# A change to a kernel

A Trainium2 kernel in Tile. Each change is traced through the code before it is run; then its result is given, and at the end why.

## The inputs

From the reference program:

~~~python
D_MODEL = 1024
BATCH = 1
SEQ = 1024
DEPTH = 1
DEC_BATCH = 8
DEC_SEQ = 1
PAST_LEN = 8192
PAGE_SIZE = 128
N_HEADS = 8
HEAD_DIM_K = 128
HEAD_DIM_V = 128
QK_DIM = N_HEADS * HEAD_DIM_K
V_DIM = N_HEADS * HEAD_DIM_V
QKV_DIM = 2 * QK_DIM + V_DIM
SHORT_CONV = 4
CHUNK = 64
CONF_DIM = D_MODEL // 2
CONF_CONV = 31
D_FF = 2816
FFN_CONV = 3
IN_COLS = QKV_DIM + V_DIM + 2 * N_HEADS + 2 * CONF_DIM + 2 * D_MODEL
NORM_EPS = 1e-6
kernel_name = "hybrid_gated_deltanet_conformer_convffn_step"
_first_inputs = setup_inputs
_narrow_inputs = setup_inputs
~~~

The reference program's inputs, by name, type and shape:

~~~text
x_prompt: float32 [1, 1024, 1024]
x_sample: float32 [8, 1, 1024]
state_delta: float32 [1, 8, 8, 128, 128]
state_qkv_conv: float32 [1, 8, 3, 3072]
state_conf_conv: float32 [1, 8, 30, 512]
state_ffn_conv: float32 [1, 8, 2, 5632]
norm_mix_w: float32 [1, 1024]
w_in: float32 [1, 1024, 7184]
conv_qkv_w: float32 [1, 4, 3072]
a_log: float32 [1, 8]
dt_bias: float32 [1, 8]
delta_norm_w: float32 [1, 128]
w_o_delta: float32 [1, 1024, 1024]
conf_conv_w: float32 [1, 31, 512]
conf_conv_b: float32 [1, 512]
conf_ln_w: float32 [1, 512]
conf_ln_b: float32 [1, 512]
w_o_conf: float32 [1, 512, 1024]
w_out: float32 [1, 1024, 1024]
norm_ffn_w: float32 [1, 1024]
w_up: float32 [1, 1024, 5632]
ffn_conv_w: float32 [1, 3, 5632]
ffn_conv_b: float32 [1, 5632]
w_down: float32 [1, 2816, 1024]
norm_final_w: float32 [1024]
~~~

## The kernel

This version passes the check below. Parts that the changes do not touch are left out, as marked.

~~~python
from contextlib import ExitStack
import numpy as np
import concourse.bass as bass
import concourse.tile as tile
from concourse import mybir
F32 = mybir.dt.float32
F32R = mybir.dt.float32r
I32 = mybir.dt.int32
AF = mybir.ActivationFunctionType
ALU = mybir.AluOpType
PSUM = bass.MemoryType.PSUM
DRAM = bass.MemoryType.DRAM
P = 128
D = 1024
KT = D // P
T = 1024
NB = 8
NT = T + NB
TH = 344
NTH = 3
NH = 8
NC = T // P
HB = 32
CONF = 512
CI = CONF // P
CW = 31
SC = 4
FF = 2816
NF = FF // P
FW = 3
EPS = 1e-6
MAGIC = 1597463007.0
QS = float(P) ** -0.5
C_ID = 0
C_ONE = 128
# ... lines 36 to 44 left out
IN_SHAPES = dict(
    xT=(KT, P, NT), wq=(NH, P, KT, P), wk=(NH, P, KT, P), wv=(NH, P, KT, P), wz=(NH, P, KT, P),
    wba=(P, KT, P), wa=(CI, P, KT, P), wb=(CI, P, KT, P), wga=(KT, P, KT, P), wgb=(KT, P, KT, P),
    wod=(KT, P, KT, P), woc=(KT, P, CI, P), wout=(KT, P, KT, P), wup=(2 * NF, P, KT, P), wdn=(NF, P, KT, P),
    const=(P, C_ALL), cqw=(P, NH, 3, SC), ccw=(P, CI, CW), ccv=(P, 3, CI), cfw=(P, 2 * NF, FW), cfb=(P, 2 * NF),
    nrm=(P, 3, KT), dnw=(P, 1), bab=(16, 1), alog=(1, NH),
    sqkv=(NH, P, 3, NB, SC), sconf=(CI, P, NB, CW), sffn=(P, 2 * NF, NB, FW), sdel=(NH, P, NB, P),
)
OUT_SHAPES = dict(
    y=(KT, P, NT), dp=(P, NH, P), qp=(P, 24, SC - 1), cp=(P, CI, CW - 1), fp=(P, 2 * NF, FW - 1),
    ds=(NH, P, NB, P), qs=(NH, P, 3, NB, SC), cs=(CI, P, NB, CW), fs=(P, 2 * NF, NB, FW),
)
def body(tc, I, O):
    nc = tc.nc
    top = ExitStack()
    R = dict(reuse_waits="tile")
    def mul(out, a, b):
        nc.vector.tensor_tensor(out=out, in0=a, in1=b, op=ALU.mult)
    def add(out, a, b):
        nc.vector.tensor_tensor(out=out, in0=a, in1=b, op=ALU.add)
    def sub(out, a, b):
        nc.vector.tensor_tensor(out=out, in0=a, in1=b, op=ALU.subtract)
    def stt(out, a, s, b, op0, op1):
        nc.vector.scalar_tensor_tensor(out=out, in0=a, scalar=s, in1=b, op0=op0, op1=op1)
    def split(hi, lo, x):
# ... lines 70 to 75 stand in the diff
        ap = top.enter_context(tc.tile_pool(name="act", bufs=1, side="left", **R))
        mmp = top.enter_context(tc.tile_pool(name="mmp", bufs=3, space=PSUM, **R))
        const = cp.tile([P, C_N], F32, name="const")
        nc.sync.dma_start(const, I["const"][:, 0:C_N])
        ident = const[:, C_ID:C_ID + P]
        ones = const[:, C_ONE:C_ONE + P]
# ... lines 82 to 86 left out
        nc.sync.dma_start(nrm, I["nrm"])
        th = [(t * TH, TH, TH if t < 2 else T - 2 * TH) for t in range(NTH)]
        def rsqrt(out, x, pool, shape, iters=3):
            t = pool.tile(shape, F32, tag="rs_t", name="rs_t")
            nc.vector.tensor_scalar(out=out.bitcast(I32), in0=x.bitcast(I32), scalar1=-0.5, scalar2=MAGIC,
                                    op0=ALU.mult, op1=ALU.add)
            for _ in range(iters):
                mul(t, out, out)
                stt(t, t, -0.5, x, ALU.mult, ALU.mult)
# ... lines 96 to 109 stand in the diff
        wstate = dict(i=0, ready=[], n=len(wlist))
        def load_w(src, pool, htag="whi", ltag="wlo", bufs=3):
            kt = src.shape[1]
            raw = wp.tile([P, kt, P], F32, tag="wraw", name="wraw")
            nc.sync.dma_start(raw, src)
# ... lines 115 to 121 stand in the diff
                wstate["ready"].append(load_w(wlist[wstate["i"]], wp))
                wstate["i"] += 1
            w = wstate["ready"].pop(0)
            if wstate["i"] < wstate["n"]:
# ... lines 126 to 145 stand in the diff
            x = pool.tile([P, nj], F32, tag="nrm_x", name="nrm_x")
            nc.vector.memset(x, 1.0)
# ... lines 148 to 162 stand in the diff
            for t, (t0, n, _) in enumerate(th):
                xt = xp.tile([P, KT, TH], F32, tag="xt", name="xt")
                acc = xp.tile([P, TH], F32, tag="acc", name="acc")
                for k in range(KT):
                    nc.sync.dma_start(xt[:, k, :], I["xT"][k, :, t0:t0 + n])
                    if k == 0:
                        nc.scalar.activation(acc, xt[:, k, :], AF.Square)
                    else:
                        sq = xp.tile([P, TH], F32, tag="sq", name="sq")
                        nc.scalar.activation(sq, xt[:, k, :], AF.Square)
                        add(acc, acc, sq)
                rb = col_rsqrt(xp, lambda: psn.tile([P, 3], F32, tag="nrm_c", name="nrm_c"),
                               lambda: psn.tile([P, TH], F32, tag="nrm_b", name="nrm_b"), acc, TH, 1.0 / D)
                for k in range(KT):
                    stt(xt[:, k, :], xt[:, k, :], nrm[:, 0, k:k + 1], rb, ALU.mult, ALU.mult)
                    split(hhi[t][:, k, :], hlo[t][:, k, :], xt[:, k, :])
        cqw = cp.tile([P, NH, 3, SC], F32, name="cqw")
        ccw = cp.tile([P, CI, CW], F32, name="ccw")
# ... lines 181 to 184 left out
        for tl, nm in ((cqw, "cqw"), (ccw, "ccw"), (ccv, "ccv"), (dnw, "dnw"), (bab, "bab")):
            nc.sync.dma_start(tl, I[nm])
        nc.sync.dma_start(alog, I["alog"].broadcast_to([P, NH]))
        d_gc = dram.tile([2, NH * NC, P], F32, name="d_gc")
        d_dec = dram.tile([2, NB, NH], F32, name="d_dec")
        d_og = dram.tile([2, NH, P, T], F32, name="d_og")
        d_c = dram.tile([CI, P, T], F32, name="d_c")
        d_ga = dram.tile([KT, P, NT], F32, name="d_ga")
# ... lines 193 to 196 left out
        dp = hs.enter_context(tc.tile_pool(name="dp", bufs=1, side="right", **R))
# ... lines 198 to 204 left out
        hp = hstk.enter_context(tc.tile_pool(name="hp", bufs=1, side="right", **R))
        pst = hs.enter_context(tc.tile_pool(name="pst", bufs=2, space=PSUM, **R))
        psc = hs.enter_context(tc.tile_pool(name="psc", bufs=1, space=PSUM, **R))
        qpo = hp.tile([P, 24, SC - 1], F32, name="qpo")
# ... lines 209 to 211 left out
        def trp():
            return pst.tile([P, 512], F32, tag="tr", name="tr")
        NG = NH * NC
        bcol = hp.tile([P, NH, NC], F32, name="bcol")
        gcc = hp.tile([P, NH, NC], F32, name="gcc")
        gam = hp.tile([P, NH, NC], F32, name="gam")
        eg = hp.tile([P, NH, NC], F32, name="eg")
        gl = hp.tile([P, NH, NC], F32, name="gl")
        def tiles3(todo):
            for t in range(NTH):
# ... lines 222 to 225 left out
        def beta_alpha(bas):
            scr = hp.tile([P, T], F32, tag="vs", name="scr")
            used = dict(n=0)
            cum = hp.tile([P, 3, P], F32, tag="kt", name="cum")
            nc.sync.dma_start(cum.rearrange("p a b -> p (a b)"), I["const"][:, C_TRI:C_ALL])
# ... lines 231 to 235 left out
                return v.rearrange("p (c e) -> p c e", e=sh[-1]) if len(sh) > 1 else v
            btp = trp()
            btv = btp[:, 0:144].rearrange("p (c e) -> p c e", e=16)
# ... lines 239 to 244 stand in the diff
            nc.vector.tensor_copy(bt[0:NB, NC, :], btv[0:NB, NC, :])
            sh = [P, NC + 1, NH]
            be, ab, e, s, s2, pl, g = [carve(NC + 1, NH) for _ in range(7)]
# ... lines 248 to 251 left out
            stt(ab, al, -1.0, al, ALU.mult, ALU.max)
            nc.scalar.activation(e, ab, AF.Exp, scale=-1.0)
            nc.vector.tensor_scalar(out=s, in0=e, scalar1=2.0, scalar2=None, op0=ALU.add)
            nc.vector.reciprocal(out=s2, in_=s)
            mul(s, e, s2)
            mul(s2, s, s)
            nc.vector.tensor_scalar(out=pl, in0=s2, scalar1=1.0 / 17, scalar2=None, op0=ALU.mult)
            for d in (15, 13, 11, 9, 7, 5, 3):
                stt(pl, pl, 1.0 / d, s2, ALU.add, ALU.mult)
            stt(pl, pl, 1.0, s, ALU.add, ALU.mult)
            nc.vector.tensor_scalar(out=e, in0=al, scalar1=0.0, scalar2=None, op0=ALU.max)
# ... lines 263 to 268 stand in the diff
                return p_[:, 0:NG].rearrange("p (c h) -> p h c", h=NH)
            nc.vector.tensor_copy(gcc, csum(mid))
            nc.scalar.activation(gam, csum(tri), AF.Exp)
# ... lines 272 to 277 stand in the diff
                gr = carve(P)[0:NG]
                nc.vector.tensor_copy(gr, rp[0:NG, 0:P])
                nc.sync.dma_start(d_gc[i], gr)
            ad = carve(NH)[0:NB]
            nc.scalar.activation(ad, g[0:NB, NC, :], AF.Exp)
            nc.sync.dma_start(d_dec[0], ad)
            nc.sync.dma_start(d_dec[1], be[0:NB, NC, :])
# ... lines 285 to 290 stand in the diff
            w = cqw[:, h, j, :]
            def ev(t, ps, t0, n, npr):
                nc.scalar.copy(raw[:, SC - 1 + t0:SC - 1 + t0 + npr], ps[:, 0:npr])
# ... lines 294 to 304 stand in the diff
                if t == 2:
                    nc.scalar.activation(zdec[:, h, :], ps[:, npr:n], AF.Silu)
            tiles3([(next_w(), ev)])
        def glu_tiles(i, extra=()):
            u = hp.tile([P, CW - 1 + T], F32, tag="u", name="u")
            stc = hp.tile([P, NB, CW], F32, tag="stc", name="stc")
            nc.sync.dma_start(stc, I["sconf"][i])
            nc.gpsimd.memset(u[:, 0:CW - 1], 0.0)
            sbs = {}
            def ev_b(t, ps, t0, n, npr):
                sbs[t] = hp.tile([P, TH], F32, tag="sb", name="sb")
                nc.scalar.activation(sbs[t], ps, AF.Sigmoid)
            def ev_a(t, ps, t0, n, npr):
                mul(u[:, CW - 1 + t0:CW - 1 + t0 + npr], ps[:, 0:npr], sbs[t][:, 0:npr])
                if t == 2:
                    mul(stc[:, :, CW - 1], ps[:, npr:n], sbs[t][:, npr:n])
            tiles3(list(extra) + [(next_w(), ev_b), (next_w(), ev_a)])
            nc.gpsimd.tensor_copy(cpo[:, i, :], u[:, T:T + CW - 1])
            return u, stc
        def conf_conv(i, u, stc):
            nc.sync.dma_start(O["cs"][i], stc)
            acc = hp.tile([P, T], F32, tag="cacc", name="cacc")
# ... lines 327 to 333 stand in the diff
            nc.vector.tensor_scalar(out=cdec[:, i, :], in0=cdec[:, i, :], scalar1=ccv[:, 0, i:i + 1], scalar2=None,
                                    op0=ALU.add)
        CP = NT // 4
        def conf_norm():
            for q in range(4):
                t0 = q * CP
                c = hp.tile([P, CI, CP], F32, tag="u", name="c")
                scr = hp.tile([P, 3, CP], F32, tag="cacc", name="cscr")
                hi = hp.tile([P, CI, CP], F32R, tag="raw", name="chh", bufs=2)
                lo = hp.tile([P, CI, CP], F32R, tag="raw", name="cll", bufs=2)
                s, acc, sq = scr[:, 0], scr[:, 1], scr[:, 2]
                npr = min(CP, T - t0)
                nc.sync.dma_start(c[:, :, 0:npr], d_c[:, :, t0:t0 + npr].rearrange("i p t -> p i t"))
                if npr < CP:
                    nc.vector.tensor_copy(c[:, :, npr:CP], cdec)
# ... lines 349 to 354 stand in the diff
                    sub(c[:, i, :], c[:, i, :], mp[:, 0:CP])
# ... lines 356 to 362 stand in the diff
                    split(hi[:, i, :], lo[:, i, :], c[:, i, :])
                for x, v in enumerate((hi, lo)):
                    nc.sync.dma_start(d_ch[x, :, :, t0:t0 + CP].rearrange("i p t -> p i t"), v.bitcast(F32))
        def gate(dst):
            sg = hp.tile([P, NT], F32, tag="sg", name="sg")
            def ev(t, ps, t0, n, npr):
                nc.scalar.activation(sg[:, t0:t0 + n], ps, AF.Sigmoid)
# ... lines 370 to 401 stand in the diff
                for i in range(4):
                    c = half * 4 + i
                    nc.tensor.matmul(gv[:, i, :], kT[:, cs[c]], kT[:, cs[c]], start=True, stop=True)
# ... lines 405 to 410 stand in the diff
            ab = hp.tile([P, HB, HB], F32, tag="ab", name="ab")
            for g in range(4):
                nc.sync.dma_start(ab[HB * g:HB * (g + 1)].rearrange("p i j -> p (i j)"),
# ... lines 414 to 425 stand in the diff
                nc.sync.dma_start(d_x[g::4].rearrange("s b c r -> (b c) s r"), xr[HB * g:HB * (g + 1)])
            dt = hp.tile([P, NC, HB], F32, tag="dt", name="dt")
# ... lines 428 to 444 stand in the diff
                for i in range(4):
# ... lines 446 to 452 stand in the diff
                for half in range(2):
                    g = trp()
                    gv = g.rearrange("p (c i) -> p c i", i=P)
                    for i in range(4):
                        nc.tensor.transpose(gv[:, i, :], src[:, cs[half * 4 + i]], ident)
# ... lines 458 to 463 stand in the diff
            zv = zp[:, 0:256].rearrange("p (c i) -> p c i", i=HB)
# ... lines 465 to 476 stand in the diff
                for e in ev:
# ... lines 478 to 499 stand in the diff
            for c in range(NC):
                if c > 0:
# ... lines 502 to 511 stand in the diff
                if c > 0:
# ... lines 513 to 526 stand in the diff
            mul(x, rqs, rqs)
            stt(x, ms, 1.0 / P, x, ALU.mult, ALU.mult)
# ... lines 529 to 541 stand in the diff
                ol = hp.tile([P, 256], F32R, tag="ol", name="ol")
                sl = slice(256 * qr, 256 * qr + 256)
                stt(og, g, dnw, zT[:, sl], ALU.mult, ALU.mult)
# ... lines 545 to 550 stand in the diff
            nc.sync.dma_start(Sb, I["sdel"][h])
            qd = hp.tile([P, 3, NB], F32, tag="qd", name="qd")
            pr = hp.tile([P, 3, NB, SC], F32, tag="prd", name="prd")
            for j in range(3):
                mul(pr[:, j], sq_[:, j], cqw[:, h, j, :].unsqueeze(1).to_broadcast([P, NB, SC]))
            nc.vector.tensor_reduce(out=qd, in_=pr, op=ALU.add, axis=mybir.AxisListType.X)
            nc.scalar.activation(qd, qd, AF.Silu)
            kq = hp.tile([P, 2, NB], F32, tag="kq", name="kq")
# ... lines 559 to 564 stand in the diff
            nc.vector.tensor_scalar(out=x, in0=ps[:, 0:16], scalar1=EPS, scalar2=None, op0=ALU.add)
            rsqrt(r, x, hp, [P, 16])
            mul(kq[:, 0], qd[:, 1, :], r[:, NB:16])
# ... lines 568 to 573 stand in the diff
            for b in range(NB):
                nc.tensor.matmul(up[:, b, :], Sb[:, b, :], kq[:, :, b], start=True, stop=True)
            vn = hp.tile([P, NB], F32, tag="vnd", name="vnd")
            t2 = hp.tile([P, NB], F32, tag="t2d", name="t2d")
            mul(vn, up[:, :, 0], adec[:, :, h])
            sub(vn, qd[:, 2, :], vn)
            mul(vn, vn, bdec[:, :, h])
# ... lines 581 to 586 stand in the diff
            nc.scalar.copy(vr, vp[0:NB, 0:P])
            nc.sync.dma_start(d_vn[h], vr)
# ... lines 589 to 601 stand in the diff
            r2 = hp.tile([P, NH, NB], F32, name="r2")
            nc.vector.tensor_scalar(out=x2, in0=ps3[:, 0:64], scalar1=1.0 / P, scalar2=EPS, op0=ALU.mult, op1=ALU.add)
# ... lines 604 to 656 stand in the diff
        chi = ogp.tile([P, CI, NT], F32R, name="chi")
        clo = ogp.tile([P, CI, NT], F32R, name="clo")
        oghi = ogp.tile([P, NH, NT], F32R, name="oghi")
        oglo = ogp.tile([P, NH, NT], F32R, name="oglo")
        for i, v in enumerate((chi, clo)):
            nc.sync.dma_start(v.bitcast(F32), d_ch[i].rearrange("i p t -> p i t"))
        for i, v in enumerate((oghi, oglo)):
            nc.sync.dma_start(v[:, :, 0:T].bitcast(F32), d_og[i].rearrange("h p t -> p h t"))
        split(oghi[:, :, T:NT], oglo[:, :, T:NT], ogd)
        def orhs(t):
            t0 = t * TH
            return (lambda k: oghi[:, k, t0:t0 + TH]), (lambda k: oglo[:, k, t0:t0 + TH])
        def crhs(t):
            t0 = t * TH
            return (lambda k: chi[:, k, t0:t0 + TH]), (lambda k: clo[:, k, t0:t0 + TH])
        mhi = [ap.tile([P, KT, TH], F32R, tag=f"ahi{t}", name=f"mhi{t}") for t in range(NTH)]
        mlo = [ap.tile([P, KT, TH], F32R, tag=f"alo{t}", name=f"mlo{t}") for t in range(NTH)]
        for m in range(KT):
            wc, wd_ = next_w(), next_w()
            for t, (t0, n, npr) in enumerate(th):
                sg = ogp.tile([P, TH], F32, tag="sgb", name="sgb", bufs=2)
                nc.sync.dma_start(sg, d_gb[m, :, t0:t0 + n])
                sa = ogp.tile([P, TH], F32, tag="sga", name="sga", bufs=2)
                nc.sync.dma_start(sa, d_ga[m, :, t0:t0 + n])
                ps = mmtile()
                gemm(ps, wc, crhs(t), CI)
                mul(sg, ps, sg)
                ps = mmtile()
                gemm(ps, wd_, orhs(t), KT)
                mul(sa, ps, sa)
                add(sa, sa, sg)
                split(mhi[t][:, m, :], mlo[t][:, m, :], sa)
# ... lines 689 to 691 left out
        rp_ = fst.enter_context(tc.tile_pool(name="res", bufs=1, side="right", **R))
        x1 = [rp_.tile([P, KT, TH], F32, name=f"x1_{t}") for t in range(NTH)]
        nsp = fst.enter_context(tc.tile_pool(name="nsp", bufs=1, side="right", **R))
        mm2 = fst.enter_context(tc.tile_pool(name="mm2", bufs=3, space=PSUM, **R))
        psn2 = fst.enter_context(tc.tile_pool(name="psn2", bufs=1, space=PSUM, **R))
        alt = dict(i=0)
# ... lines 698 to 704 left out
        nacc = [None] * NTH
        def sq_acc(t, src, m, key):
            if m == 0:
                nacc[t] = nsp.tile([P, TH], F32, tag="nacc", name="nacc", bufs=2)
                nc.scalar.activation(nacc[t], src, AF.Square)
            else:
                sq = nsp.tile([P, TH], F32, tag="nsq", name="nsq", bufs=2)
                nc.scalar.activation(sq, src, AF.Square)
                add(nacc[t], nacc[t], sq)
        ost = ExitStack()
        op_ = ost.enter_context(tc.tile_pool(name="op", bufs=2, side="right", **R))
        wo = [None] * KT
        h2hi, h2lo = [None] * NTH, [None] * NTH
        def norm2(t):
            rb = col_rsqrt(nsp, psc_, psb_, nacc[t], TH, 1.0 / D)
            h2hi[t] = ap.tile([P, KT, TH], F32R, tag=f"ahi{t}", name=f"h2hi{t}")
            h2lo[t] = ap.tile([P, KT, TH], F32R, tag=f"alo{t}", name=f"h2lo{t}")
            for k in range(KT):
                hh = nsp.tile([P, TH], F32, tag="hh", name="hh", bufs=2)
                stt(hh, x1[t][:, k, :], nrm[:, 1, k:k + 1], rb, ALU.mult, ALU.mult)
                split(h2hi[t][:, k, :], h2lo[t][:, k, :], hh)
        def load_wo(m):
            wo[m] = load_w(I["wout"][m], wp) if m < 2 else load_w(I["wout"][m], op_, f"oh{m}", f"ol{m}", 1)
        load_wo(0)
        for t, (t0, n, npr) in enumerate(th):
            for m in range(KT):
                if t == 0 and m + 1 < KT:
                    load_wo(m + 1)
                xs = op_.tile([P, TH], F32, tag="xs", name="xs")
                nc.sync.dma_start(xs, I["xT"][m, :, t0:t0 + n])
                ps = mmtile2()
                gemm(ps, wo[m], ((lambda k: mhi[t][:, k, :]), (lambda k: mlo[t][:, k, :])), KT)
                add(x1[t][:, m, :], ps, xs)
# ... lines 738 to 740 left out
        fp_ = fst.enter_context(tc.tile_pool(name="ffn", bufs=1, side="right", **R))
        stf = fp_.tile([P, 2 * NF, NB, FW], F32, name="stf")
        nc.sync.dma_start(stf, I["sffn"])
        cfw = fp_.tile([P, 2 * NF, FW], F32, name="cfw")
        cfb = fp_.tile([P, 2 * NF], F32, name="cfb")
        nc.sync.dma_start(cfw, I["cfw"])
        nc.sync.dma_start(cfb, I["cfb"])
        fpo = fp_.tile([P, 2 * NF, FW - 1], F32, name="fpo")
        G = 2
        ups = [I["wup"][i] for i in range(2 * NF)]
# ... lines 751 to 757 left out
        def up_tile(i, raw, acc):
            get_up(i)
            get_up(i + 1)
            nc.gpsimd.memset(raw[:, 0:FW - 1], 0.0)
            for t, (t0, n, npr) in enumerate(th):
                ps = mmtile2()
                gemm(ps, upw[i], h2rhs(t), KT)
                nc.scalar.copy(raw[:, FW - 1 + t0:FW - 1 + t0 + npr], ps[:, 0:npr])
                nc.scalar.activation(acc[:, t0:t0 + npr], ps[:, 0:npr], AF.Identity, bias=cfb[:, i:i + 1],
                                     scale=cfw[:, i, 2:3])
                if t == 2:
                    nc.scalar.copy(stf[:, i, :, FW - 1], ps[:, npr:n])
            for j in (1, 0):
                stt(acc[:, 0:T], raw[:, j:j + T], cfw[:, i, j:j + 1], acc[:, 0:T], ALU.mult, ALU.add)
# ... lines 772 to 777 left out
        def up_group(g):
            for f in range(G * g, G * g + G):
                raw = fp_.tile([P, FW - 1 + T], F32, tag="rg", name="rg")
# ... lines 781 to 783 left out
                raw = fp_.tile([P, FW - 1 + T], F32, tag="rv", name="rv")
# ... lines 785 to 811 left out
        for t, (t0, n, npr) in enumerate(th):
# ... lines 813 to 815 left out
            rb = col_rsqrt(nsp, psc_, psb_, nacc[t], TH, 1.0 / D)
# ... lines 817 to 875 left out
def _unlayout(r):
# ... lines 877 to 887 left out
    cs = r["cs"].transpose(1, 0, 2, 3)
# ... lines 889 to 908 left out
~~~

## The check

Each version is built for the chip and then run in the instruction-level simulator with its race detector on. The run must end, and the outputs must be finite and agree with the reference within bounds. A version can fail by a data race, a semaphore race, a deadlock, NaN or inf, wrong values, a read of memory that it has not written, or a refusal by the build. The simulator fills memory that was never written with NaN and refuses most reads of bytes that still belong to an earlier tile. Tile gives a tile its slot at its first write; tiles of one tag take their slots in the order in which the code first writes them, while other ready work may be reordered; a deadlock over slots is found when the kernel is built.

## Change 1, to the kernel above

~~~diff
--- before.py
+++ after.py
@@ -70,6 +70,7 @@
         nc.scalar.copy(hi, x)
         sub(lo, x, hi.bitcast(F32))
     with top:
+        top.enter_context(tc.manual_schedule(engines={mybir.EngineType.PE}))
         dram = top.enter_context(tc.tile_pool(name="dram", bufs=1, space=DRAM))
         cp = top.enter_context(tc.tile_pool(name="const", bufs=1, side="left", **R))
         wp = top.enter_context(tc.tile_pool(name="wp", bufs=2, side="left", **R))
@@ -96,14 +97,14 @@
                 stt(out, t, 1.5, out, ALU.add, ALU.mult)
         wlist = [I["wba"]]
         for h in range(NH):
-            if h > 0:
-                wlist.append(I["wz"][h - 1])
             if h % 2 == 0:
                 wlist += [I["wb"][h // 2], I["wa"][h // 2]]
             elif h < NH - 1:
                 wlist += [I["wga"][h - 1], I["wga"][h]]
+            if h > 0:
+                wlist.append(I["wz"][h - 1])
             wlist += [I["wk"][h], I["wq"][h], I["wv"][h]]
-        wlist += [I["wz"][NH - 1], I["wga"][6], I["wga"][7]]
+        wlist += [I["wga"][6], I["wga"][7], I["wz"][NH - 1]]
         wlist += [I["wgb"][m] for m in range(KT)]
         for m in range(KT):
             wlist += [I["woc"][m], I["wod"][m]]
@@ -115,7 +116,8 @@
             hi = pool.tile([P, kt, P], F32R, tag=htag, name="whi", bufs=bufs)
             lo = pool.tile([P, kt, P], F32R, tag=ltag, name="wlo", bufs=bufs)
             with tc.high_priority():
-                split(hi, lo, raw)
+                for k in range(0, kt, 4):
+                    split(hi[:, k:k + 4], lo[:, k:k + 4], raw[:, k:k + 4])
             return hi, lo
         def next_w():
             if not wstate["ready"]:
@@ -126,20 +128,41 @@
                 wstate["ready"].append(load_w(wlist[wstate["i"]], wp))
                 wstate["i"] += 1
             return w
+        bg = []
+        def tick():
+            for job in list(bg):
+                if job["wait"] > 1:
+                    job["wait"] -= 1
+                    continue
+                try:
+                    job["wait"] = next(job["gen"]) or 1
+                except StopIteration:
+                    job["done"] = True
+                    bg.remove(job)
+        def spawn(gen):
+            job = dict(gen=gen, wait=1, done=False)
+            bg.append(job)
+            return job
+        def finish(job):
+            while not job["done"]:
+                tick()
         def gemm(ps, w, rhs, kt, first=True, last=True):
             wh, wl = w
             rh, rl = rhs
+            n = 0
             for k in range(kt):
-                nc.tensor.matmul(ps, wh[:, k, :], rh(k), start=first and k == 0, stop=False)
-                nc.tensor.matmul(ps, wh[:, k, :], rl(k), start=False, stop=False)
-                nc.tensor.matmul(ps, wl[:, k, :], rh(k), start=False, stop=last and k == kt - 1)
+                for lhs, r in ((wh, rh), (wh, rl), (wl, rh)):
+                    nc.tensor.matmul(ps, lhs[:, k, :], r(k), start=first and n == 0, stop=last and n == 3 * kt - 1)
+                    n += 1
+                    if n % 8 == 0:
+                        tick()
         def mmtile():
             return mmp.tile([P, TH], F32, tag="mm", name="mm")
         hhi = [ap.tile([P, KT, TH], F32R, tag=f"ahi{t}", name=f"hhi{t}") for t in range(NTH)]
         hlo = [ap.tile([P, KT, TH], F32R, tag=f"alo{t}", name=f"hlo{t}") for t in range(NTH)]
         def hrhs(t):
             return (lambda k: hhi[t][:, k, :]), (lambda k: hlo[t][:, k, :])
-        def col_rsqrt(pool, ps1, ps2, acc, w, scale):
+        def col_rsqrt_g(pool, ps1, ps2, acc, w, scale):
             nj = -(-w // P)
             ps = ps1()
             r = pool.tile([P, nj], F32, tag="nrm_r", name="nrm_r")
@@ -148,15 +171,25 @@
             for j in range(nj):
                 n = min(P, w - j * P)
                 nc.tensor.matmul(ps[0:n, j:j + 1], acc[:, j * P:j * P + n], ones[:, 0:1], start=True, stop=True)
+            for j in range(nj):
+                n = min(P, w - j * P)
                 nc.vector.tensor_scalar(out=x[0:n, j:j + 1], in0=ps[0:n, j:j + 1], scalar1=scale, scalar2=EPS,
                                         op0=ALU.mult, op1=ALU.add)
             rsqrt(r, x, pool, [P, nj])
+            yield 4
             rb = ps2()
             for j in range(nj):
                 n = min(P, w - j * P)
                 nc.tensor.matmul(rb[:, j * P:j * P + n], r[0:n, j:j + 1].to_broadcast([n, P]), ident[0:n, 0:n],
                                  start=True, stop=True)
             return rb[:, 0:w]
+        def col_rsqrt(*a):
+            g = col_rsqrt_g(*a)
+            while True:
+                try:
+                    next(g)
+                except StopIteration as e:
+                    return e.value
         with ExitStack() as st:
             xp = st.enter_context(tc.tile_pool(name="xp", bufs=2, side="right", **R))
             psn = st.enter_context(tc.tile_pool(name="psn", bufs=1, space=PSUM, **R))
@@ -239,6 +272,7 @@
             for c in range(NC):
                 nc.tensor.transpose(btv[:, c, :], bas[:, c * P:(c + 1) * P], ident[0:16, 0:16])
             nc.tensor.transpose(btv[0:NB, NC, :], bas[:, T:NT], ident[0:16, 0:16])
+            yield 2
             bt = carve(NC + 1, 16)
             nc.vector.memset(bt[:, NC, :], 0.0)
             nc.vector.tensor_copy(bt[:, 0:NC, :], btv[:, 0:NC, :])
@@ -263,6 +297,7 @@
             stt(pl, pl, 2.0, e, ALU.mult, ALU.add)
             stt(g, pl, -1.0, ng.unsqueeze(1).to_broadcast(sh), ALU.mult, ALU.mult)
             gs = g[:, 0:NC, :].rearrange("p c h -> p (c h)")
+            yield 10
             def csum(mat):
                 p_ = trp()
                 nc.tensor.matmul(p_[:, 0:NG], mat, gs, start=True, stop=True)
@@ -272,6 +307,7 @@
             nc.scalar.activation(eg, csum(suf), AF.Exp)
             nc.scalar.activation(gl, csum(ones), AF.Exp)
             nc.vector.tensor_copy(bcol, be[:, 0:NC, :].rearrange("p c h -> p h c"))
+            yield 4
             for i, src in enumerate((gcc, gam)):
                 rp = trp()
                 nc.tensor.transpose(rp[0:NG, 0:P], src.rearrange("p h c -> p (h c)"), ident)
@@ -285,6 +321,7 @@
             for i, dst in enumerate((adec, bdec)):
                 nc.sync.dma_start(dst.rearrange("p a b -> p (a b)"),
                                   d_dec[i:i + 1].rearrange("o a b -> o (a b)").broadcast_to([P, NB * NH]))
+            flags["ba"] = True
         def qkv_tile(h, j, dst, sq):
             raw = hp.tile([P, NT], F32, tag="raw", name="raw", bufs=2)
             nc.gpsimd.memset(raw[:, 0:SC - 1], 0.0)
@@ -294,11 +331,12 @@
                 nc.scalar.activation(dst[:, t0:t0 + npr], ps[:, 0:npr], AF.Copy, scale=w[:, 3:4])
                 if t == 2:
                     nc.scalar.copy(sq[:, j, :, SC - 1], ps[:, npr:n])
+                    nc.gpsimd.tensor_copy(qpo[:, 8 * j + h, :], raw[:, T:T + SC - 1])
+                d = dst[:, t0:t0 + npr]
+                for i in (2, 1, 0):
+                    stt(d, raw[:, t0 + i:t0 + i + npr], w[:, i:i + 1], d, ALU.mult, ALU.add)
+                nc.scalar.activation(d, d, AF.Silu)
             tiles3([(next_w(), ev)])
-            for i in (2, 1, 0):
-                stt(dst, raw[:, i:i + T], w[:, i:i + 1], dst, ALU.mult, ALU.add)
-            nc.gpsimd.tensor_copy(qpo[:, 8 * j + h, :], raw[:, T:T + SC - 1])
-            nc.scalar.activation(dst, dst, AF.Silu)
         def z_tile(h, dst):
             def ev(t, ps, t0, n, npr):
                 nc.scalar.activation(dst[:, t0:t0 + npr], ps[:, 0:npr], AF.Silu)
@@ -327,7 +365,9 @@
             nc.scalar.activation(acc, u[:, CW - 1:CW - 1 + T], AF.Identity, bias=ccv[:, 0, i:i + 1],
                                  scale=ccw[:, i, CW - 1:CW])
             for j in range(CW - 1):
-                stt(acc, u[:, j:j + T], ccw[:, i, j:j + 1], acc, ALU.mult, ALU.add)
+                for o in (0, 512):
+                    stt(acc[:, o:o + 512], u[:, j + o:j + o + 512], ccw[:, i, j:j + 1], acc[:, o:o + 512], ALU.mult, ALU.add)
+                    yield
             nc.sync.dma_start(d_c[i], acc)
             mul(stc, stc, ccw[:, i, :].unsqueeze(1).to_broadcast([P, NB, CW]))
             nc.vector.tensor_reduce(out=cdec[:, i, :], in_=stc, op=ALU.add, axis=mybir.AxisListType.X)
@@ -349,6 +389,7 @@
                 add(s, c[:, 0, :], c[:, 1, :])
                 add(s, s, c[:, 2, :])
                 add(s, s, c[:, 3, :])
+                yield 5
                 mp = trp()
                 nc.tensor.matmul(mp[:, 0:CP], meanm, s, start=True, stop=True)
                 for i in range(CI):
@@ -356,7 +397,8 @@
                     nc.scalar.activation(acc if i == 0 else sq, c[:, i, :], AF.Square)
                     if i:
                         add(acc, acc, sq)
-                rb = col_rsqrt(hp, trp, trp, acc, CP, 1.0 / CONF)
+                yield 5
+                rb = yield from col_rsqrt_g(hp, trp, trp, acc, CP, 1.0 / CONF)
                 for i in range(CI):
                     stt(c[:, i, :], c[:, i, :], ccv[:, 1, i:i + 1], rb, ALU.mult, ALU.mult)
                     nc.scalar.activation(c[:, i, :], c[:, i, :], AF.Silu, bias=ccv[:, 2, i:i + 1])
@@ -370,32 +412,39 @@
             tiles3([(next_w(), ev)])
             nc.sync.dma_start(dst, sg)
         cs = [slice(c * P, (c + 1) * P) for c in range(NC)]
-        def delta_a(h, kT, qT):
+        flags = dict(ba=False)
+        def delta_a(X):
+            h, kT = X["h"], X["kT"]
+            while not flags["ba"]:
+                yield
             d_a = dram.tile([4, NC, HB, HB], F32, tag="d_a", name="d_a", bufs=2)
             d_x = dram.tile([HB, 4, NC, HB], F32, tag="d_x", name="d_x", bufs=2)
-            ssp = trp()
-            for i, src in enumerate((kT, qT)):
-                sq = hp.tile([P, T], F32, tag="ab", name="sq")
-                nc.scalar.activation(sq, src, AF.Square)
-                for c in range(NC):
-                    nc.tensor.matmul(ssp[:, NC * i + c:NC * i + c + 1], sq[:, cs[c]], ones[:, 0:1], start=True, stop=True)
-            ss = hp.tile([P, 16], F32, tag="ss", name="ss")
-            rk = hp.tile([P, 16], F32, tag="rk", name="rk", bufs=2)
-            nc.vector.tensor_scalar(out=ss, in0=ssp[:, 0:16], scalar1=EPS, scalar2=None, op0=ALU.add)
-            rsqrt(rk, ss, hp, [P, 16])
-            sc = hp.tile([P, 4, NC], F32, tag="sc", name="sc", bufs=2)
-            brk, c1, nc1g, rqs = [sc[:, i, :] for i in range(4)]
-            mul(brk, rk[:, 0:NC], bcol[:, h, :])
-            mul(c1, brk, rk[:, 0:NC])
-            stt(nc1g, c1, -1.0, gam[:, h, :], ALU.mult, ALU.mult)
-            nc.vector.tensor_scalar(out=rqs, in0=rk[:, NC:16], scalar1=QS, scalar2=None, op0=ALU.mult)
             gr = hp.tile([P, NC, P], F32, tag="gr", name="gr")
             nc.sync.dma_start(gr.rearrange("p c i -> p (c i)"),
                               d_gc[0, h * NC:(h + 1) * NC].rearrange("c i -> (c i)").unsqueeze(0).broadcast_to([P, T]))
             am = hp.tile([P, NC, P], F32, tag="am", name="am")
+            yield 2
             for c in range(NC):
                 stt(am[:, c, :], gr[:, c, :], gcc[:, h, c:c + 1], M1, ALU.subtract, ALU.max)
+                if c % 2:
+                    yield
             nc.scalar.activation(am, am, AF.Exp, scale=-1.0)
+            sq = hp.tile([P, T], F32, tag="ab", name="sq")
+            nc.scalar.activation(sq, kT, AF.Square)
+            yield 3
+            ssp = trp()
+            for c in range(NC):
+                nc.tensor.matmul(ssp[:, c:c + 1], sq[:, cs[c]], ones[:, 0:1], start=True, stop=True)
+            ss = hp.tile([P, NC], F32, tag="ss", name="ss")
+            rk = hp.tile([P, NC], F32, tag="rk", name="rk")
+            sc = hp.tile([P, 4, NC], F32, tag="sc", name="sc", bufs=2)
+            brk, c1, nc1g, rqs = [sc[:, i, :] for i in range(4)]
+            nc.vector.tensor_scalar(out=ss, in0=ssp[:, 0:NC], scalar1=EPS, scalar2=None, op0=ALU.add)
+            rsqrt(rk, ss, hp, [P, NC])
+            mul(brk, rk, bcol[:, h, :])
+            mul(c1, brk, rk)
+            stt(nc1g, c1, -1.0, gam[:, h, :], ALU.mult, ALU.mult)
+            yield 3
             for half in range(2):
                 g = trp()
                 gv = g.rearrange("p (c i) -> p c i", i=P)
@@ -405,6 +454,7 @@
                 for i in range(4):
                     c = half * 4 + i
                     stt(am[:, c, :], gv[:, i, :], c1[:, c:c + 1], am[:, c, :], ALU.mult, ALU.mult)
+                yield
             for b in range(4):
                 nc.sync.dma_start(d_a[b].rearrange("c i j -> i c j"),
                                   am[HB * b:HB * (b + 1), :, HB * b:HB * (b + 1)])
@@ -414,12 +464,15 @@
                                   d_a.rearrange("b c i j -> (b c) (i j)"))
             xx = hp.tile([P, HB, 8], F32, tag="xx", name="xx")
             nc.gpsimd.tensor_copy(xx.rearrange("p i s -> p (i s)"), X0c)
+            yield 4
             tmp = hp.tile([P, HB, 8], F32, tag="xt", name="xt")
             for j in range(HB - 1):
                 n, s = HB - 1 - j, j // 4 + 1
                 mul(tmp[:, 0:n, 0:s], ab[:, j + 1:HB, j:j + 1].to_broadcast([P, n, s]),
                     xx[:, j:j + 1, 0:s].to_broadcast([P, n, s]))
                 sub(xx[:, j + 1:HB, 0:s], xx[:, j + 1:HB, 0:s], tmp[:, 0:n, 0:s])
+                if j % 2:
+                    yield
             xr = hp.tile([P, 8, HB], F32, tag="xt", name="xr")
             nc.vector.tensor_copy(xr, xx.rearrange("p i s -> p s i"))
             for g in range(4):
@@ -428,17 +481,27 @@
             for b in range(4):
                 nc.sync.dma_start(dt[HB * b:HB * (b + 1)].rearrange("p c r -> p (c r)"),
                                   d_x[:, b].rearrange("i c r -> i (c r)"))
-            return dict(h=h, kT=kT, qT=qT, gr=gr, am=am, dt=dt, d_x=d_x, sc=(brk, c1, nc1g, rqs))
-        def delta_b(X, vT, zT):
-            h, kT, qT, gr, am, dt, d_x = [X[k] for k in ("h", "kT", "qT", "gr", "am", "dt", "d_x")]
+            X.update(gr=gr, am=am, sc=(brk, c1, nc1g, rqs))
+            yield 6
+            X.update(dt=dt, d_x=d_x)
+        def delta_b(X):
+            h, kT, qT, vT = X["h"], X["kT"], X["qT"], X["vT"]
+            while "gr" not in X:
+                yield
+            gr, am = X["gr"], X["am"]
             brk, c1, nc1g, rqs = X["sc"]
             pt = hp.tile([P, NC, P], F32, tag="pt", name="pt")
             for c in range(NC):
                 stt(pt[:, c, :], gr[:, c, :], gcc[:, h, c:c + 1], M2, ALU.subtract, ALU.min)
+                if c % 2:
+                    yield
             nc.scalar.activation(pt, pt, AF.Exp)
             gr2 = hp.tile([P, NC, P], F32, tag="gr", name="gr2")
             nc.sync.dma_start(gr2.rearrange("p c i -> p (c i)"),
                               d_gc[1, h * NC:(h + 1) * NC].rearrange("c i -> (c i)").unsqueeze(0).broadcast_to([P, T]))
+            sq = hp.tile([P, T], F32, tag="oo", name="sq")
+            nc.scalar.activation(sq, qT, AF.Square)
+            yield 2
             for half in range(2):
                 g = trp()
                 gv = g.rearrange("p (c i) -> p c i", i=P)
@@ -446,7 +509,16 @@
                     c = half * 4 + i
                     nc.tensor.matmul(gv[:, i, :], kT[:, cs[c]], qT[:, cs[c]], start=True, stop=True)
                 mul(pt[:, 4 * half:4 * half + 4, :], gv, pt[:, 4 * half:4 * half + 4, :])
+                yield
+            ssp = trp()
+            for c in range(NC):
+                nc.tensor.matmul(ssp[:, c:c + 1], sq[:, cs[c]], ones[:, 0:1], start=True, stop=True)
+            ss = hp.tile([P, NC], F32, tag="ss", name="ss")
+            nc.vector.tensor_scalar(out=ss, in0=ssp[:, 0:NC], scalar1=EPS, scalar2=None, op0=ALU.add)
+            rsqrt(rqs, ss, hp, [P, NC])
+            nc.vector.tensor_scalar(out=rqs, in0=rqs, scalar1=QS, scalar2=None, op0=ALU.mult)
             mul(qT, qT, gr2.rearrange("p c i -> p (c i)"))
+            yield
             kt = hp.tile([P, NC, P], F32, tag="kt", name="kt")
             vs = hp.tile([P, NC, P], F32, tag="vs", name="vs")
             for src, dst, scl in ((vT, vs, brk), (kT, kt, eg[:, h, :])):
@@ -458,6 +530,10 @@
                     for i in range(4):
                         c = half * 4 + i
                         nc.scalar.activation(dst[:, c, :], gv[:, i, :], AF.Copy, scale=scl[:, c:c + 1])
+                    yield 2
+            while "dt" not in X:
+                yield
+            dt, d_x = X["dt"], X["d_x"]
             for b in range(4):
                 nc.sync.dma_start(tt[HB * b:HB * (b + 1), :, HB * b:HB * (b + 1)], d_x[:, b])
             zp = trp()
@@ -465,12 +541,13 @@
             zs = hp.tile([P, NC, HB], F32, tag="zs", name="zs")
             xs = hp.tile([P, NC, HB], F32, tag="xs", name="xs")
             ev, odd = (slice(0, 32), slice(64, 96)), (slice(32, 64), slice(96, 128))
+            nc.vector.transpose(out=xs.rearrange("p c i -> p (c i)"), in_=dt.rearrange("p c i -> p (c i)"))
             for c in range(NC):
                 for e, o in zip(ev, odd):
                     nc.tensor.matmul(zv[e, c, :], am[o, c, e], dt[o, c, :], start=True, stop=True)
-            nc.vector.transpose(out=xs.rearrange("p c i -> p (c i)"), in_=dt.rearrange("p c i -> p (c i)"))
             for e in ev:
                 nc.scalar.activation(zs[e], zv[e], AF.Copy, scale=-1.0)
+            yield 2
             tp_ = trp()
             tv = tp_[:, 0:256].rearrange("p (c i) -> p c i", i=HB)
             for c in range(NC):
@@ -478,22 +555,26 @@
                     nc.tensor.matmul(tv[e, c, :], xs[e, c, :], zs[e, c, :], start=True, stop=True)
             for e, o in zip(ev, odd):
                 nc.scalar.copy(tt[e, :, o], tv[e])
+            yield 2
             t1p = trp()
             t1v = t1p.rearrange("p (c i) -> p c i", i=64)
             z2p = trp()
             z2v = z2p.rearrange("p (c i) -> p c i", i=64)
             for c in range(NC):
                 nc.tensor.transpose(t1v[0:64, c, :], tt[0:64, c, 0:64], ident[0:64, 0:64])
+            for c in range(NC):
                 nc.tensor.matmul(z2v[0:64, c, :], am[64:128, c, 0:64], tt[64:128, c, 64:128], start=True, stop=True)
             t1 = hp.tile([64, NC, 64], F32, tag="zs", name="t1")
             z2 = hp.tile([64, NC, 64], F32, tag="xs", name="z2")
             nc.scalar.copy(t1, t1v[0:64])
             nc.scalar.activation(z2, z2v[0:64], AF.Copy, scale=-1.0)
+            yield 2
             t2p = trp()
             t2v = t2p.rearrange("p (c i) -> p c i", i=64)
             for c in range(NC):
                 nc.tensor.matmul(t2v[0:64, c, :], t1[:, c, :], z2[:, c, :], start=True, stop=True)
             nc.scalar.copy(tt[0:64, :, 64:128], t2v[0:64])
+            yield 2
             S = None
             oo = hp.tile([P, NC, P], F32, tag="oo", name="oo")
             ms = hp.tile([P, NC], F32, tag="ms", name="ms", bufs=2)
@@ -502,10 +583,16 @@
                     pk = psc.tile([P, P], F32, tag="ch", name="pk")
                     nc.tensor.matmul(pk, kT[:, cs[c]], S, start=True, stop=True)
                     stt(vs[:, c, :], pk, nc1g[:, c:c + 1], vs[:, c, :], ALU.mult, ALU.add)
+                    po = psc.tile([P, P], F32, tag="o", name="po")
+                    nc.tensor.matmul(po, qT[:, cs[c]], S, start=True, stop=False)
+                    yield
+                else:
+                    po = psc.tile([P, P], F32, tag="o", name="po")
                 pv = psc.tile([P, P], F32, tag="ch", name="pv")
                 nc.tensor.matmul(pv, tt[:, c, :], vs[:, c, :], start=True, stop=True)
                 vn = hp.tile([P, P], F32, tag="vn", name="vn", bufs=2)
                 nc.scalar.copy(vn, pv)
+                yield
                 psS = psc.tile([P, P], F32, tag="S", name="psS")
                 nc.tensor.matmul(psS, kt[:, c, :], vn, start=True, stop=True)
                 Sn = hp.tile([P, P], F32, tag="S", name="S", bufs=2)
@@ -513,14 +600,12 @@
                     stt(Sn, S, gl[:, h, c:c + 1], psS, ALU.mult, ALU.add)
                 else:
                     nc.vector.tensor_copy(Sn, psS)
-                po = psc.tile([P, P], F32, tag="o", name="po")
-                if c > 0:
-                    nc.tensor.matmul(po, qT[:, cs[c]], S, start=True, stop=False)
                 nc.tensor.matmul(po, pt[:, c, :], vn, start=c == 0, stop=True)
                 S = Sn
                 nc.scalar.copy(oo[:, c, :], po)
                 jk = hp.tile([P, P], F32, tag="jk", name="jk")
                 nc.scalar.activation(jk, po, AF.Square, accum_out=ms[:, c:c + 1])
+                yield
             nc.sync.dma_start(O["dp"][:, h, :], S)
             f = hp.tile([P, NC], F32, tag="f", name="f", bufs=2)
             x = hp.tile([P, NC], F32, tag="fx", name="fx")
@@ -529,13 +614,20 @@
             nc.vector.tensor_scalar(out=x, in0=x, scalar1=EPS, scalar2=None, op0=ALU.add)
             rsqrt(f, x, hp, [P, NC])
             mul(f, f, rqs)
+            yield 4
+            while "zT" not in X:
+                yield
+            zT = X["zT"]
             for qr in range(4):
+                for i in range(2):
+                    c = qr * 2 + i
+                    nc.vector.tensor_scalar(out=oo[:, c, :], in0=oo[:, c, :], scalar1=f[:, c:c + 1], scalar2=None,
+                                            op0=ALU.mult)
+                yield
                 g = trp()[:, 0:256]
                 gv = g.rearrange("p (c i) -> p c i", i=P)
                 for i in range(2):
                     c = qr * 2 + i
-                    nc.vector.tensor_scalar(out=oo[:, c, :], in0=oo[:, c, :], scalar1=f[:, c:c + 1], scalar2=None,
-                                            op0=ALU.mult)
                     nc.tensor.transpose(gv[:, i, :], oo[:, c, :], ident)
                 og = oo[:, 2 * qr:2 * qr + 2, :].rearrange("p c i -> p (c i)")
                 oh = hp.tile([P, 256], F32R, tag="oh", name="oh")
@@ -545,6 +637,7 @@
                 split(oh, ol, og)
                 nc.sync.dma_start(d_og[0, h, :, sl], oh.bitcast(F32))
                 nc.sync.dma_start(d_og[1, h, :, sl], ol.bitcast(F32))
+                yield
         def decode(h, sq_):
             nc.sync.dma_start(O["qs"][h], sq_)
             Sb = hp.tile([P, NB, P], F32, tag="Sb", name="Sb")
@@ -559,6 +652,7 @@
             s2 = hp.tile([P, 2, NB], F32, tag="s2", name="s2")
             r = hp.tile([P, 16], F32, tag="rd", name="rd")
             nc.scalar.activation(s2, qd[:, 0:2, :], AF.Square)
+            yield 3
             ps = trp()
             nc.tensor.matmul(ps[:, 0:16], ones, s2.rearrange("p a b -> p (a b)"), start=True, stop=True)
             x = hp.tile([P, 16], F32, tag="xd", name="xd")
@@ -568,6 +662,7 @@
             stt(kq[:, 1], qd[:, 0, :], QS, r[:, 0:NB], ALU.mult, ALU.mult)
             dk = hp.tile([P, NB], F32, tag="dk", name="dk")
             mul(dk, kq[:, 0], kq[:, 1])
+            yield 4
             ps = trp()
             nc.tensor.matmul(ps[:, 0:NB], ones, dk, start=True, stop=True)
             up = ps[:, 16:32].rearrange("p (b j) -> p b j", j=2)
@@ -581,6 +676,7 @@
             mul(t2, up[:, :, 1], adec[:, :, h])
             mul(od[:, h, :], ps[:, 0:NB], vn)
             add(od[:, h, :], od[:, h, :], t2)
+            yield 3
             vp = trp()
             nc.tensor.transpose(vp[0:NB, 0:P], vn, ident)
             vr = hp.tile([NB, P], F32, tag="vr", name="vr")
@@ -589,13 +685,16 @@
             vb = hp.tile([P, NB, P], F32, tag="vb", name="vb")
             nc.sync.dma_start(vb.rearrange("p h v -> p (h v)"),
                               d_vn[h].rearrange("h v -> (h v)").unsqueeze(0).broadcast_to([P, NB * P]))
+            yield 6
             for b in range(NB):
+                yield
                 nc.scalar.activation(vb[:, b, :], vb[:, b, :], AF.Copy, scale=kq[:, 0, b:b + 1])
                 stt(Sb[:, b, :], Sb[:, b, :], adec[:, b, h:h + 1], vb[:, b, :], ALU.mult, ALU.add)
             nc.sync.dma_start(O["ds"][h], Sb)
         def decode_end():
             so = hp.tile([P, NH, NB], F32, name="so")
             nc.scalar.activation(so, od, AF.Square)
+            yield 3
             ps3 = trp()
             nc.tensor.matmul(ps3[:, 0:64], ones, so.rearrange("p a b -> p (a b)"), start=True, stop=True)
             x2 = hp.tile([P, 64], F32, name="x2")
@@ -604,53 +703,67 @@
             rsqrt(r2.rearrange("p a b -> p (a b)"), x2, hp, [P, 64])
             mul(od, od, r2)
             stt(ogd, od, dnw, zdec, ALU.mult, ALU.mult)
-        prev = None
+        jb, Xs = [], []
+        def chain_b():
+            for h in range(NH):
+                while len(Xs) <= h:
+                    yield
+                yield from delta_b(Xs[h])
+                Xs[h]["done"] = True
+        def wait_b(h):
+            while h >= 0 and not Xs[h].get("done"):
+                tick()
+        zTs = {}
         for h in range(NH):
-            if prev is not None:
-                zT = hp.tile([P, T], F32, tag="zT", name="zT")
-                z_tile(h - 1, zT)
-                delta_b(prev[0], prev[1], zT)
-            conv = None
             if h % 2 == 0:
                 extra = []
                 if h == 0:
                     bas = hp.tile([16, NT], F32, tag="sg", name="bas")
                     def ev_ba(t, ps, t0, n, npr):
                         nc.scalar.activation(bas[:, t0:t0 + n], ps[0:16, :], AF.Identity, bias=bab)
+                        if t == NTH - 1:
+                            jb.append(spawn(beta_alpha(bas)))
                     extra = [(next_w(), ev_ba)]
                 u, stc = glu_tiles(h // 2, extra)
-                conv = (h // 2, u, stc)
+                conv = spawn(conf_conv(h // 2, u, stc))
                 if h == 0:
-                    beta_alpha(bas)
+                    spawn(chain_b())
             elif h < NH - 1:
                 gate(d_ga[h - 1])
                 gate(d_ga[h])
+            if h > 0:
+                wait_b(h - 2)
+                Xs[h - 1]["zT"] = hp.tile([P, T], F32, tag="zT", name="zT")
+                z_tile(h - 1, Xs[h - 1]["zT"])
             sq_ = hp.tile([P, 3, NB, SC], F32, tag="stq", name="stq", bufs=2)
             nc.sync.dma_start(sq_, I["sqkv"][h])
             kT = hp.tile([P, T], F32, tag="kT", name="kT", bufs=2)
             qkv_tile(h, 1, kT, sq_)
+            X = dict(h=h, kT=kT)
+            ja = spawn(delta_a(X))
             qT = hp.tile([P, T], F32, tag="qT", name="qT", bufs=2)
+            X["qT"] = qT
             qkv_tile(h, 0, qT, sq_)
-            X = delta_a(h, kT, qT)
             vT = hp.tile([P, T], F32, tag="vT", name="vT")
             qkv_tile(h, 2, vT, sq_)
-            if conv:
-                conf_conv(*conv)
-            if prev is not None:
-                decode(h - 1, prev[2])
-            prev = (X, vT, sq_)
-        zT = hp.tile([P, T], F32, tag="zT", name="zT")
-        z_tile(NH - 1, zT)
-        delta_b(prev[0], prev[1], zT)
+            X["vT"] = vT
+            Xs.append(X)
+            spawn(decode(h, sq_))
+        gate(d_ga[6])
+        gate(d_ga[7])
+        wait_b(NH - 2)
+        Xs[NH - 1]["zT"] = hp.tile([P, T], F32, tag="zT", name="zT")
+        z_tile(NH - 1, Xs[NH - 1]["zT"])
         nc.sync.dma_start(O["qp"], qpo)
         nc.sync.dma_start(O["cp"], cpo)
-        gate(d_ga[6])
-        gate(d_ga[7])
-        decode(NH - 1, prev[2])
-        conf_norm()
-        decode_end()
+        finish(conv)
+        cn = spawn(conf_norm())
         for m in range(KT):
             gate(d_gb[m])
+        while bg:
+            tick()
+        for _ in decode_end():
+            pass
         hstk.close()
         mst = ExitStack()
         ogp = mst.enter_context(tc.tile_pool(name="ogp", bufs=1, side="right", **R))
~~~

### Trace

1. The diff in order.
 - `tc.manual_schedule(engines={PE})` is entered for the whole body.
 - `wlist` puts `wz` after `wb/wa` or `wga`, and the tail becomes `wga6, wga7, wz7`.
 - `load_w` splits by 4 k-rows.
 - `bg/tick/spawn/finish` are new, and `gemm` calls `tick()` every 8 matmuls.
 - `col_rsqrt_g` is a generator with a wrapper `col_rsqrt`.
 - `beta_alpha`, `conf_conv`, `conf_norm`, `delta_a`, `delta_b`, `decode` and `decode_end` become generators.
 - `qkv_tile` does taps and Silu per t.
 - The q norm moves to `delta_b` (tag `oo` for `sq`, `rqs` inside `sc`); `rk` has one buffer and NC columns.
 - `po` is opened earlier; the t1/z2 loop is split.
 - The head loop is rewritten with `chain_b`, `wait_b` and early gates.

2. Weight order. h=0 consumes wba, wb, wa, wk, wq, wv. Odd h<7 consumes two `gate`s, then z(h-1), k, q, v. Even h>0 consumes wb, wa, z, k, q, v. h=7 consumes z6, k, q, v; then gate 6, gate 7, z7, and eight wgb. This matches `wlist` item by item. The split by `range(0, kt, 4)` gives k=0,4 for kt=8 and k=0 for kt=4, so all rows are covered.

3. Gemm flags. n runs 0..23 for kt=8; start only at n=0, stop only at n=23. The ticks after n=8 and 16 insert other matmuls inside the open group. Could a `start` there clear the group's bits? The Trainium skill says first_mm clears one 2 KiB bank; `mmp`, `pst` and `psc` tiles are bank-padded and live tiles do not share a bank. The open `po` group is safe for the same reason: `start=True` at c>0 before the yield, `start=c == 0` false after it. At c=0 the late matmul starts the group itself.

4. Per-chunk taps in `qkv_tile`. t=0: raw columns 3..346 are written and d=0..343 reads columns i..i+343 with i≤2, within the memset plus the written part. t=1: d=344..687 reads 344..689; written up to 690. t=2: npr=336, reads up to 1025, written up to 1026. `qpo` copies 1024..1026, just written. Silu touches only its own d columns, which no later tap reads. Closed.

5. Tick arithmetic. A full weight tile is 3 gemms of 3 ticks: 9. An iteration is normally 18 (glu or gates), then z, k, q, v at 36. Take t=0 at the end of k0. `beta_alpha` is spawned at its last t; b and a follow with 6 ticks if `tiles3` iterates t outside (its inside is left out), then k0 with 9. Its segments run at ticks 1, 3, 13, 17, so the flag is set at t=2. Every table `delta_a` reads has been emitted by then.
 `delta_a(0)`: gr at t=2, am at 4..7, sq at 8, ssp at 11, gv at 14 and 15, xx at 16, the 31-step solve at 20..35, `gr` published at 35, `dt` at 41.
 `delta_b` from its first step s=1: pt at 1..4, gr2 at 5, gv at 7 and 8, ssp at 9, vT/kT transposes at 10, 12, 14, 16, zp at 18, tp_ at 20, t1p/z2p at 22, then about 23 steps of the c loop; zT is wanted near 50, end near 60.

6. Is zT read before it is written? `Xs[h - 1]["zT"]` is set before `z_tile` fills it, and `z_tile` ticks nine times. `delta_b(0)` starts at t=36, where z0 is being made, so it reads zT some fifty ticks later. For later heads, one iteration holds about 54 ticks against 60 for the chain, so `wait_b(h - 2)` still has to tick, and `delta_b(h-1)` begins only as z(h-1) starts. Head 7: z7 k7 q7 v7 and two gates give 54, and `wait_b(6)` ticks out the rest before z7. All z evictions are emitted first.

7. Does a PE program order close a slot cycle? Fixed PE order makes this the main danger: an eviction blocked on a slot whose release needs a later PE instruction.
 `vT` has one buffer. v(h+1) starts 27 ticks after `delta_b(h)`; its readers, the vT transposes, are emitted at 10 and 12. Head 0: transposes at t=45, 47, and v1 begins at t=63. Closed by position.
 `gr` has one buffer and gr2 shares the tag. `delta_a(h+1)` first runs at step 19; gr2(h) is written at 5 and read by `mul(qT, ...)` at 9. Head 0: gr2 at t=40, `delta_a(1)` at t=55. If these crossed there would be a cycle; they do not.
 `am` has one buffer. am(h+1) is first written near step 21, while z2p still reads am(h) at 22. That z2p needs no PE result of `delta_a(h+1)`: its ssp comes at 28 and its gv at 31. DVE is not held to program order, so its blocked write can be passed by. PE reaches z2p before the gv tiles that need am(h+1). Closed by position.
 `dt`: the next write is near step 53, against reads up to 18. `kT`, `qT`, `sc` have two slots, and `wait_b(h - 2)` finishes the older head first.

8. PSUM `tr` slots (two). Each `trp()` tile's PE writes sit between two yields, so no half-written tile is carried. `btp` is carried over `yield 2` and `col_rsqrt_g`'s `ps` is not; btp's remaining readers are DVE copies needing no later PE work. t1p and z2p take both slots together, released by ACT copies that depend on finished PE work. `ch`, `o`, `S`: only `chain_b` uses them, in sequence.

9. Other shared tags. `u`, `stc`, `cacc`: `conf_conv` needs about 61 ticks; the next glu comes after 27+18+36=81. `finish(conv)` precedes `conf_norm`, which reuses `u`, `cacc`, `raw` when no qkv tile remains. `stq` and decode tags: `decode` lasts about 27 ticks against 54 between heads. `bas` shares `sg` with `gate`; its transposes are emitted at the first tick. `vs`/`kt` scratch of `beta_alpha` ends at t=2, before `delta_b(0)`.

10. Numerics and termination. `rqs` is written by `rsqrt(rqs, ss, ...)` and scaled by QS before `mul(f, f, rqs)`; `ssp` uses qT before `mul(qT, qT, gr2...)`, because the Square is emitted earlier. `brk` takes the k norm only. `conf_conv` covers columns 0..511 and 512..1023. `wait_b` terminates, since each waited head already has zT, vT and the `gr` and `dt` of its `delta_a`. `while bg` drains every job before `decode_end` and `hstk.close()`.

11. zv and tv write quadrants of one bank from two row tiles, as text the diff leaves in place; the two go to different quadrants. The t1/z2 split writes two different tiles, so two banks.

12. Space: `rk` shrinks, `sq` of q joins `oo` at equal size, no bank is added.

13. Weighing. No fault was reached. The riskiest new access is the single-buffer `am`/`gr`/`vT` reuse between `delta_a(h+1)` or `qkv_tile(h+1, 2)` and `delta_b(h)` under fixed PE order; `wait_b(h - 2)` before z, with 18 to 27 ticks after it, closes it. The residual doubt is a slot deadlock from the omitted lines of the later phases. The forecast is a pass.

Verdict before the run: it passes the check (chance of passing: 77 in 100).

### Result

The version passed the check.

## Why change 1 passed

A near version produced NaN or inf:

~~~text
NonfiniteError: d_gc_344 has 131072 nan elements, 100%
~~~

From that version to this one:

~~~diff
--- before.py
+++ after.py
@@ -322,4 +322,5 @@
                 nc.sync.dma_start(dst.rearrange("p a b -> p (a b)"),
                                   d_dec[i:i + 1].rearrange("o a b -> o (a b)").broadcast_to([P, NB * NH]))
+            flags["ba"] = True
         def qkv_tile(h, j, dst, sq):
             raw = hp.tile([P, NT], F32, tag="raw", name="raw", bufs=2)
@@ -412,6 +413,9 @@
             nc.sync.dma_start(dst, sg)
         cs = [slice(c * P, (c + 1) * P) for c in range(NC)]
+        flags = dict(ba=False)
         def delta_a(X):
             h, kT = X["h"], X["kT"]
+            while not flags["ba"]:
+                yield
             d_a = dram.tile([4, NC, HB, HB], F32, tag="d_a", name="d_a", bufs=2)
             d_x = dram.tile([HB, 4, NC, HB], F32, tag="d_x", name="d_x", bufs=2)
@@ -700,5 +704,5 @@
             mul(od, od, r2)
             stt(ogd, od, dnw, zdec, ALU.mult, ALU.mult)
-        jobs_b, Xs = [], []
+        jb, Xs = [], []
         def chain_b():
             for h in range(NH):
@@ -719,5 +723,5 @@
                         nc.scalar.activation(bas[:, t0:t0 + n], ps[0:16, :], AF.Identity, bias=bab)
                         if t == NTH - 1:
-                            spawn(beta_alpha(bas))
+                            jb.append(spawn(beta_alpha(bas)))
                     extra = [(next_w(), ev_ba)]
                 u, stc = glu_tiles(h // 2, extra)
~~~

The easiest break is `delta_a` for head 0 reading `d_gc` before `beta_alpha` has written it. Both are now generators stepped by `tick()`, so the order of emitted code depends on tick counts. Tile tracks dependencies from the access history in code order; a read emitted ahead of the write is not held for it.

The guard is `while not flags["ba"]: yield`, released by `flags["ba"] = True` after the last line of `beta_alpha`. It works whatever the tick count.

The near version lacks that pair; its other two hunks only rename a list and store the job. `beta_alpha` runs its segments on ticks 1, 3, 13 and 17 and writes `d_gc` in the last. If `tiles3` takes t outermost (its inside is left out), six ticks of b and a plus nine of k0 pass before `delta_a` is spawned. Its first step, on tick 16, would then emit the `gr` load one tick too early.

The message fits: `d_gc` holds 2·64·128 = 16384 values, but the `gr` load broadcasts 1024 of them to 128 partitions, which is 131072, all NaN because never written. The rule comes from the stated check: never-written memory is NaN. The near version on a chip was not run; it would likely load stale DRAM.

The trace in hindsight. The forecast was right. Step 5 decided it in part: its ticks 1, 3, 13, 17 and "the flag is set at t=2" recount correctly, and "Every table `delta_a` reads has been emitted by then" is the needed fact. It did not quote the `while not flags["ba"]` line or see that without it the load comes a tick early, and step 13 named another access as riskiest.

False steps: step 6, "Head 7: z7 k7 q7 v7": it is z6, as step 2 has it; the sum 54 stands. Step 9, "`decode` lasts about 27 ticks": its yields 3, 4, 3, 6 and eight single ones end on tick 25. Step 6, "`delta_b(0)` starts at t=36, where z0 is being made": t=36 is the last tick of the second gate, and z0 begins just after it. Step 7, "`delta_a(h+1)` first runs at step 19": with t=36 as step 1, its own t=55 is step 20, so its figures for am, ssp and gv each move up by one. am(h+1) is then first written in the same tick as z2p and after it, since `chain_b` stands earlier in `bg`; the conclusion that nothing crosses stands.

The tick positions rested on the left-out `tiles3`. The pass settles step 13's slot-deadlock doubt for the build.

To carry over. When straight-line code becomes interleaved generators, check for each DRAM or table read that the writing generator has emitted its write first, by an explicit flag rather than by a tick count.
